# A change to a kernel

A Trainium2 kernel in raw Bass. Each change is traced through the code before it is run; then its result is given, and at the end why.

## The inputs

From the reference program:

~~~python
D_MODEL = 1024
BATCH = 1
SEQ = 256
DEPTH = 1
CHUNK = 64
N_ATTN_HEADS = 8
HEAD_DIM = 64
D_ATTN = N_ATTN_HEADS * HEAD_DIM
D_LRU = D_MODEL - D_ATTN
N_LRU_BLOCKS = 8
LRU_BLOCK = D_LRU // N_LRU_BLOCKS
CONV_WIDTH = 4
LRU_C = 8.0
N_IDX_HEADS = 8
IDX_DIM = 64
TOPK_MAX = 256
Q_BLOCK = 128
NUM_BUCKETS = 32
MAX_DISTANCE = 128
D_FF = 2816
N_MOD = 9
EPS = 1e-6
SPLIT_SIZES = (D_ATTN, D_ATTN, D_ATTN, N_IDX_HEADS * IDX_DIM, IDX_DIM, N_IDX_HEADS, D_LRU, D_LRU)
D_IN = sum(SPLIT_SIZES)
DEPTH_2 = 2
HGRN_WIDTH = D_MODEL // 4
HGRN_HEADS = HGRN_WIDTH // HEAD_DIM
HGRN_KEY_DIM = HEAD_DIM
HGRN_VAL_DIM = HEAD_DIM
HGRN_KEY_WIDTH = HGRN_HEADS * HGRN_KEY_DIM
HGRN_CHUNK = 64
ATTN_WIDTH = 3 * D_MODEL // 8
ATTN_HEADS = ATTN_WIDTH // HEAD_DIM
DILATED_PAIRS = ((128, 1), (512, 4), (2048, 16))
ATTN_BLOCK = 128
MAX_DISTANCE_2 = 2048
SSM_WIDTH = D_MODEL - HGRN_WIDTH - ATTN_WIDTH
SSM_HEADS = SSM_WIDTH // HEAD_DIM
SSM_GROUPS = 2
SSM_STATE = 128
SSM_CONV = 4
def setup_inputs(seed=0):
    out = dict(first_inputs(seed))
    for name, value in second_inputs(seed + 1).items():
        if name != "x":
            out[name + "_2"] = value
    return out
def setup_inputs(seed=0):
    import zlib
    import numpy as np
    out = dict(_drawn_inputs(seed))
    spreads = {}
    factors = {'lru_conv_b': 3.131,
     'lru_b_a': 8.0,
     'lru_b_i': 8.0,
     'hgrn_norm_w_2': 8.0,
     'q_norm_w_2': 8.0,
     'k_norm_w_2': 8.0,
     'rel_bias_2': 5.023,
     'ssm_conv_b_2': 3.081,
     'ssm_d_2': 8.0,
     'ssm_norm_w_2': 3.837,
     'ffn_norm_w_2': 8.0,
     'peer_w_query_2': 3.271,
     'peer_sub_keys_2': 3.271,
     'peer_down_2': 3.576,
     'peer_up_2': 3.219}
    for name, (base, spread) in spreads.items():
        noise = np.random.default_rng([zlib.crc32(name.encode()), seed]).standard_normal(out[name].shape)
        drawn = base * np.exp(spread * noise) if base else spread * noise
        out[name] = jnp.asarray(drawn.astype(out[name].dtype))
    for name, factor in factors.items():
        out[name] = (out[name] * factor).astype(out[name].dtype)
    return out
~~~

## The kernel

This version passes the check below. Parts that the changes do not touch are left out, as marked.

~~~python
from contextlib import ExitStack
import numpy as np
import concourse.bass as bass
from concourse import mybir
F32 = mybir.dt.float32
U32 = mybir.dt.uint32
BF16 = mybir.dt.bfloat16
F32R = mybir.dt.float32r
ALU = mybir.AluOpType
ACT = mybir.ActivationFunctionType
AX = mybir.AxisListType
P = 128
S = 256
TB = S // P
D = 1024
KC = D // P
# ... lines 17 to 19 left out
BANK = 512
# ... lines 21 to 23 left out
N_MOD = 9
HEADS = 8
# ... lines 26 to 28 left out
ADA_SLOTS = 4
ADA_TILES = 4
ABSENT, TAKEN = -3.0e38, -3.3e38
LAYERS = 2
A2 = 6
# ... lines 34 to 36 left out
K16 = 16
# ... lines 38 to 58 left out
FIRST, HOME = {}, []
for _name, _stored, _order in STREAM:
    FIRST[_name] = len(HOME)
# ... lines 62 to 69 left out
def columns(spec):
    at, out = 0, {}
    for name, n in spec:
        out[name] = at
        at += n
    return out, at
SMALL1 = [("b_ada", 72), ("pre_g", 24), ("post_g", 24), ("conv_w", 16), ("conv_b", 4), ("b_a", 4),
          ("b_i", 4), ("lam", 4), ("attn_g", 4), ("lru_g", 4), ("w_idx", 64), ("w_a", 256), ("w_i", 256), ("rel", 8), ("rel2", 6)]
SMALL2 = [("attn_norm", 8), ("ffn_norm", 8), ("mix_g", 8), ("qn", 1), ("kn", 1), ("conv_w", 28), ("conv_b", 7),
# ... lines 79 to 85 stand in the diff
def program(nc, wts, ada, c_row, small1, small2, consts, consts1, x_in, lb_in, normrow, experts, out):
    ctx = ExitStack()
    with ctx:
        def sb(name, shape, dt=F32, stack=ctx):
            return stack.enter_context(nc.sbuf_tensor(name, shape, dt))
        def sem(name):
            return ctx.enter_context(nc.semaphore(name))
        cst = sb("cst", [P, WC])
        x = sb("x", [P, TB, D])
        ring = sb("ring", [P, SLOTS, TILE])
        bias_d0 = sb("bias_d0", [P, A2, P])
        bias_d1 = sb("bias_d1", [P, A2, S])
# ... lines 98 to 101 left out
        PS = ctx.enter_context(nc.psum_tensor("PS", [P, 8, BANK], F32))
        strip_t5 = nc.dram_tensor("strip_t5", (P, HEADS * BANK), F32, kind="Internal").ap()
        strips_one = nc.dram_tensor("strips_one", (HEADS + A2, BANK), F32, kind="Internal").ap()
        strip_dil = nc.dram_tensor("strip_dil", (P, A2 * BANK), F32, kind="Internal").ap()
        def C(name, n=None, rows=P):
            w = dict(CONST)[name]
# ... lines 108 to 114 stand in the diff
            attn_root attn_normed attn_T attn_by_scalar lam_in lam_exp lru_conv lru_gates lru_gates_sig lru_rate lru_decay
            lru_mult_in lru_mult lru_root lru_gelu lru_out lru_sq lru_sumsq lru_merged
            chain_v smalls2_loaded layer_small norm_row_loaded
            in_sq in_root xn_ready xn_T hT_in u_copied hg_T lev_ready lev_done merged cross_copied dt_in dt_exp halo xb_T
            xT_ready conv_done xbc_silu rates_ready qk_sq qk_sums qk_root qk_normed qk_T qk_ready o_done o_sq o_root ssm_in
            ssm_copied cum_in cum_exp cum_T decay_exp w_ready ssm_y y_gated y_sq y_root logits_ready max_ready probs_ready
# ... lines 121 to 123 left out
            out_stored""".split()
# ... lines 125 to 127 left out
        ada_loaded = [sem(f"ada_loaded{i}") for i in range(ADA_SLOTS)]
        one = ExitStack()
        row1 = sb("row1", [P, D], stack=one)
        xn = sb("xn", [P, TB, D], stack=one)
        lgt1 = xn.rearrange("p a n -> p (a n)").rearrange("p (h n) -> p h n", h=HEADS)
        hT = sb("hT", [P, KC, S], stack=one)
# ... lines 134 to 138 left out
        cst1 = sb("cst1", [P, WC1], stack=one)
# ... lines 140 to 143 left out
        modr = sb("modr", [P, 72], stack=one)
        modc = sb("modc", [P, 72], stack=one)
        prea = sb("prea", [P, 24], stack=one)
# ... lines 147 to 156 left out
        cact = sb("cact", [P, D], stack=one)
        bias_t1 = sb("bias_t1", [P, HEADS, S], stack=one)
        scr1 = sb("scr1", [P, 4096], stack=one)
        early = sb("early", [P, ADA_SLOTS * TILE], stack=one)
        ada_ring = early.rearrange("p (a n) -> p a n", a=ADA_SLOTS)
# ... lines 162 to 179 left out
        hot = sb("hot", [P, 32, K16], stack=two)[:, :, :]
# ... lines 181 to 212 left out
        def o1(name, a=0, n=1, rows=P):
            return s1[0:rows, C1[name] + a:C1[name] + a + n]
# ... lines 215 to 240 left out
        def mixer_scalar(act, i):
            l, tb = divmod(i, TB)
            n = P * (tb + 1)
            def chunk(c):
                act.wait_ge(m["tiles_used"], FIRST[f"in_{i}"] + 2 * c + 2)
                return PS[:, c % 2, :]
            yield 1
            if i >= TB:
                act.wait_ge(m["x_added"], i - TB + 1)
            else:
                act.wait_ge(m["x_ready"], 5 + i)
                act.wait_ge(m["smalls2_loaded"], 32)
            if tb == 0:
                act.dma_start(wrow[:, :], normrow[l:l + 1, :].to_broadcast([P, D])).then_inc(m["norm_row_loaded"], 16)
            act.activation(flat(lgt)[:, 0:D], x[:, tb, :], ACT.Square, accum_out=mst[:, 0:1]).then_inc(m["in_sq"], 1)
            act.wait_ge(m["in_sq"], i + 1)
            act.activation(mst[:, 1:2], mst[:, 0:1], ACT.Sqrt, bias=C("eps"), scale=1.0 / D).then_inc(m["in_root"], 1)
            yield 6
            for b in (0, 1):
                act.wait_ge(m["xn_T"], 2 * i + b + 1)
                for c in range(4 * b, 4 * b + 4):
                    last = act.activation(hTm[:, c, :], PS[:, G2 + b, (c % 4) * P:(c % 4 + 1) * P], ACT.Copy,
                                          scale=o2(l, "attn_norm", c))
# ... lines 264 to 273 left out
            act.copy(u[:, 768:1280], a).then_inc(m["u_copied"], 1)
# ... lines 275 to 277 left out
            act.copy(u[:, 1280:1664], a[:, 0:384]).then_inc(m["u_copied"], 1)
            if tb:
                act.copy(xT[:, :, 0:3], xT[:, :, P:P + 3]).then_inc(m["halo"], 1)
# ... lines 281 to 283 left out
            act.activation(dts[:, 18:24], dts[:, 12:18], ACT.Exp, scale=-1.0).then_inc(m["dt_exp"], 1)
# ... lines 285 to 289 left out
            act.copy(xT[:, 4:7, 3:P + 3], PS[:, G5, 0:384].rearrange("p (a n) -> p a n", a=3)).then_inc(m["xT_ready"], 1)
            yield 30
            a = chunk(3)
            act.copy(u[:, 1664:2176], a).then_inc(m["u_copied"], 1)
# ... lines 294 to 296 left out
            act.copy(i_tok[:, tb, :], a[:, 256:512]).then_inc(m["u_copied"], 1)
# ... lines 298 to 305 left out
            if tb:
                yield 43
                act.wait_ge(m["lev_done"], LEV[i] + 9)
                act.copy(Wx.rearrange("p (b n) -> p b n", b=2), PS[:, G2:G2 + 2, 0:256]).then_inc(m["cross_copied"], 1)
            yield 46
            act.wait_ge(m["qk_sums"], i + 1)
            act.activation(mst[:, 16:28], mst[:, 4:16], ACT.Sqrt, bias=C("eps"), scale=1.0 / DH).then_inc(m["qk_root"], 1)
# ... lines 313 to 315 left out
            act.copy(sc[:, 0:256 * (tb + 1)], PS[:, G5, 0:256 * (tb + 1)]).then_inc(m["ssm_copied"], 1)
# ... lines 317 to 323 left out
            act.activation(kT[:, :, tb * P:(tb + 1) * P], PS[:, G2 + 1, 0:384].rearrange("p (a n) -> p a n", a=3), ACT.Copy,
                           scale=o2(l, "kn")).then_inc(m["qk_ready"], 1)
            yield 55
            act.wait_ge(m["o_done"], i + 1)
            for h in range(4):
                act.activation(osq[:, h * DH:(h + 1) * DH], PS[:, 1, h * DH:(h + 1) * DH], ACT.Square,
                               accum_out=mst[:, 28 + h:29 + h]).then_inc(m["o_sq"], 1)
            act.wait_ge(m["o_sq"], 4 * i + 4)
            act.activation(mst[:, 32:36], mst[:, 28:32], ACT.Sqrt, bias=C("eps"), scale=1.0 / DH).then_inc(m["o_root"], 1)
# ... lines 333 to 336 left out
            for h in range(M2):
                last = act.activation(E[:, h, :], PS[:, G4 + h // 3, (h % 3) * P:(h % 3 + 1) * P], ACT.Exp,
                                      bias=dts[:, 60 + h:61 + h])
            last.then_inc(m["decay_exp"], 1)
            def probs(h0, h1, part):
                act.wait_ge(m["max_ready"], 2 * i + part)
                for h in range(h0, h1):
                    last = act.activation(lgt[:, h, 0:n], lgt[:, h, 0:n], ACT.Exp, bias=mst[:, 48 + h:49 + h],
                                          accum_out=mst[:, 54 + h:55 + h])
# ... lines 346 to 353 left out
            act.copy(v_tok[:, tb, :], a[:, 128:512]).then_inc(m["u_copied"], 1)
            yield 69
            act.wait_ge(m["y_gated"], i + 1)
            for g in range(2):
                act.activation(Wx[:, 192 * g:192 * g + 192], mx[:, 640 + 192 * g:832 + 192 * g], ACT.Square,
                               accum_out=mst[:, 36 + g:37 + g]).then_inc(m["y_sq"], 1)
            act.wait_ge(m["y_sq"], 2 * i + 2)
            act.activation(mst[:, 38:40], mst[:, 36:38], ACT.Sqrt, bias=C("eps"), scale=1.0 / 192).then_inc(m["y_root"], 1)
            yield 70
            act.wait_ge(m["pa_T"], 2 * i + 1)
            act.copy(prA[:, 0:4 * n], flat(PS[:, G2:G2 + 2, :])[:, 0:4 * n]).then_inc(m["pa_copied"], 1)
            yield 72
            act.wait_ge(m["pa_T"], 2 * i + 2)
            act.copy(prB[:, 0:2 * n], PS[:, G4, 0:2 * n]).then_inc(m["pa_copied"], 1)
            yield 80
            for b in (0, 1):
                act.wait_ge(m["mix_T"], 2 * i + b + 1)
                for c in range(4 * b, 4 * b + 4):
                    last = act.activation(hTm[:, c, :], PS[:, G2 + b, (c % 4) * P:(c % 4 + 1) * P], ACT.Copy,
                                          scale=o2(l, "mix_g", c))
# ... lines 374 to 376 left out
            act.activation(flat(lgt)[:, 0:D], x[:, tb, :], ACT.Square, accum_out=mst[:, 2:3]).then_inc(m["out_sq"], 1)
            act.wait_ge(m["out_sq"], i + 1)
            act.activation(mst[:, 3:4], mst[:, 2:3], ACT.Sqrt, bias=C("eps"), scale=1.0 / D).then_inc(m["out_root"], 1)
            yield 96
            for b in (0, 1):
                act.wait_ge(m["h_T"], 2 * i + b + 1)
                act.copy(hTm[:, 4 * b:4 * b + 4, :], PS[:, G4 + b, :].rearrange("p (a n) -> p a n", a=4)).then_inc(m["hT_query"], 1)
            for c in range(2):
                yield 101 + 10 * c
                act.wait_ge(m["tiles_used"], FIRST[f"query_{i}"] + 2 * c + 2)
                act.copy(u[:, c * BANK:(c + 1) * BANK], PS[:, c, :]).then_inc(m["q_copied"], 1)
                yield 105 + 10 * c
                act.wait_ge(m["q_T"], 2 * i + c + 1)
                act.copy(u[:, D + c * BANK:D + (c + 1) * BANK], PS[:, G2 + c, :]).then_inc(m["qT_copied"], 1)
# ... lines 391 to 396 left out
        def mixer_tensor(pe, i, tile):
            l, tb = divmod(i, TB)
            n = P * (tb + 1)
            def turn(bank, src, n):
                for c in range(n):
                    last = pe.transpose(PS[:, bank, c * P:(c + 1) * P], src[:, c * P:(c + 1) * P], ident)
                return last
            def weights(name, c, part, n=BANK):
# ... lines 405 to 408 left out
                if part % 2:
                    last.then_inc(m["tiles_used"], 1)
# ... lines 411 to 425 left out
            turn(G2, mx[:, 0:512], 4).then_inc(m["xn_T"], 1)
            turn(G2 + 1, mx[:, 512:1024], 4).then_inc(m["xn_T"], 1)
# ... lines 428 to 445 left out
            turn(G4, u[:, 0:512], 4).then_inc(m["hg_T"], 1)
# ... lines 447 to 472 left out
            turn(G5, u[:, 1280:1664], 3).then_inc(m["xb_T"], 1)
# ... lines 474 to 522 left out
            turn(G2 + 1, u[:, 2048:2432], 3).then_inc(m["qk_T"], 1)
# ... lines 524 to 602 left out
            turn(G2, mx[:, 0:512], 4).then_inc(m["mix_T"], 1)
            turn(G2 + 1, mx[:, 512:1024], 4).then_inc(m["mix_T"], 1)
# ... lines 605 to 613 left out
            turn(G4, htok[:, tb, 0:512], 4).then_inc(m["h_T"], 1)
            turn(G5, htok[:, tb, 512:1024], 4).then_inc(m["h_T"], 1)
# ... lines 616 to 627 left out
            def query_turn(c):
                pe.wait_ge(m["q_copied"], 2 * i + c + 1)
                turn(G2 + c, u[:, c * BANK:(c + 1) * BANK], 4).then_inc(m["q_T"], 1)
# ... lines 631 to 652 left out
        def mixer_vector(v, V, i):
            l, tb = divmod(i, TB)
            n = P * (tb + 1)
            if i == 0:
                V(v.tensor_tensor(lbt[:, 4:6], lbt[:, 2:4], lbt[:, 0:2], ALU.subtract))
                v.sem_inc(m["layer_small"], 1)
# ... lines 659 to 664 stand in the diff
                V(v.memset(xT[:, :, 0:3], 0.0))
            v.wait_ge(m["in_root"], i + 1)
            V(v.reciprocal(mst[:, 1:2], mst[:, 1:2]))
            v.tensor_scalar(mx[:, :], x[:, tb, :], mst[:, 1:2], None, ALU.mult).then_inc(m["xn_ready"], 1)
            q, f, key = HB[:, 0:256], HB[:, 256:512], HB[:, 512:768]
            yield 16
            v.wait_ge(m["hg_T"], i + 1)
            V(v.tensor_copy(HB[:, 0:512], PS[:, G4, :]))
            if l and tb == 0:
                v.wait_ge(m["layer_small"], 2)
                V(v.tensor_scalar(lbt[:, 4:6], lbt[:, 6:8], -1.0, 1.0, ALU.mult, ALU.add))
# ... lines 676 to 680 left out
            v.tensor_scalar(key, f, -1.0, 1.0, ALU.mult, ALU.add).then_inc(m["lev_ready"], 1)
# ... lines 682 to 751 left out
            v.sem_inc(m["conv_done"], 1)
# ... lines 753 to 773 left out
            v.tensor_tensor(flat(lgt)[:, 768:1536].rearrange("p (h n) -> p h n", h=M2), da.unsqueeze(2).to_broadcast([P, M2, P]),
                            C("tri").unsqueeze(1).to_broadcast([P, M2, P]), ALU.mult).then_inc(m["rates_ready"], 1)
# ... lines 776 to 788 left out
            v.sem_inc(m["cum_in"], 1)
# ... lines 790 to 792 left out
            bias = bias_d1 if tb else bias_d0
            def maxima(h0, h1, part):
                v.wait_ge(m["logits_ready"], 2 * i + part)
                for h in range(h0, h1):
                    V.go(v.tensor_tensor_reduce(out=lgt[:, h, 0:n], in0=PS[:, G2 + h % 2, (h - h0) // 2 * n:(h - h0) // 2 * n + n],
                                                in1=bias[:, h, 0:n], scale=1.0, scalar=-3.0e38, op0=ALU.add, op1=ALU.max,
                                                accum_out=mst[:, 42 + h:43 + h]))
# ... lines 800 to 831 left out
            two_ = y.rearrange("p (g d) -> p g d", g=2)
# ... lines 833 to 839 left out
            for h in range(2):
                yield 86 + 4 * h
                v.wait_ge(m["tiles_used"], FIRST[f"out_{i}"] + 2 * h + 2)
# ... lines 843 to 890 left out
        def picks_vector(v, V, i, beside=None, opening=None):
            iota = C("iota")
# ... lines 893 to 902 left out
            def search(g, step):
# ... lines 904 to 929 left out
                elif step == 6:
                    V(v.scalar_tensor_tensor(topf[:, 208:224], topf[:, 176:192], float(NKEYS), topf[:, 192:208],
                                             ALU.mult, ALU.add))
                    if g >= 4:
                        v.wait_ge(m["ups_used"], K16 * (g - 3))
# ... lines 935 to 941 left out
            def dot(u, rr):
                for j in range(ROUND):
                    n = u * K16 + rr * ROUND + j
                    v.wait_ge(rows_loaded[n % RING], 16 * (n // RING + 1))
                    v.tensor_tensor_reduce(out=downs[:, n % RING, :], in0=downs[:, n % RING, :],
                                           in1=htok[:, tb, :], scale=1.0, scalar=0.0, op0=ALU.mult,
                                           op1=ALU.add, accum_out=dots[:, rr % 2, j:j + 1]).then_inc(m["dots_done"], 1)
# ... lines 949 to 955 left out
            def sum_of(i):
                v.wait_ge(m["ups_used"], PICKS * (i + 1))
                v.tensor_tensor(x[:, i % TB, :], x[:, i % TB, :], flat(PS[:, ACC:ACC + 2, :]), ALU.add).then_inc(m["x_added"], 1)
# ... lines 959 to 987 left out
        def picks_pool(pool):
            def gather(l, k, a):
                pool.indirect_dma_start(pairs_of_rows[:, k % RING, :, :].rearrange("p c n -> p (c n)"), None,
                                        experts.rearrange("l e d -> (l e) d"),
                                        bass.IndirectOffsetOnAxis(pick_idx[:, a, k:k + 1], 0),
                                        element_offset=l * NKEYS * NKEYS * 2 * D).then_inc(rows_loaded[k % RING], 16)
            def unit(l, a, it):
# ... lines 995 to 997 left out
                for k in range(K16):
                    if not (opening and k < RING):
                        pool.wait_ge(m["ups_used"], u * K16 + k - RING + 1)
                    if opening and k == RING - 3:
                        pool.wait_ge(m["tiles_used"], LATE[-1] + 1)
                    pool.sem_inc(m["gather_starts"], 1)
                    gather(l, k, a)
            for l in range(LAYERS):
                for a in range(4):
                    unit(l, a, 0)
                with pool.Fori(1, UNITS // 4) as it:
                    for a in range(4):
                        unit(l, a, it)
# ... lines 1011 to 1018 stand in the diff
                sp.dma_start(ring[:, n % SLOTS, 0:w], wts[HOME[n], :, 0:w]).then_inc(tile_loaded[n % SLOTS], 16)
            for tb in range(TB):
                sp.wait_ge(m["x_added"], MIXERS - TB + tb + 1)
                sp.dma_start(out[0, tb * P:(tb + 1) * P, :], x[:, tb, :]).then_inc(m["out_stored"], 16)
            sp.wait_ge(m["out_stored"], 16 * TB)
        @block.gpsimd
        def _(pool):
            for n in range(ADA_SLOTS):
                pool.dma_start(ada_ring[:, n, :], ada[n]).then_inc(ada_loaded[n], 16)
            with pool.Fori(1, N_MOD) as it:
                for j in range(ADA_SLOTS):
                    pool.wait_ge(m["mod_added"], it * 2 * ADA_SLOTS + (2 * (j + 1) - 2 * ADA_SLOTS))
                    pool.dma_start(ada_ring[:, j, :], ada[bass.ds(it * ADA_SLOTS + j, 1)].rearrange("a p n -> (a p) n"))\
                        .then_inc(ada_loaded[j], 16)
# ... lines 1033 to 1041 left out
        def _(act):
            squares = Count(m["sq_done"])
            def mean_square(src, n, col, width, done, out=junk):
                act.activation(out[:, 0:n], src, ACT.Square, accum_out=stat[:, col:col + 1]).then_inc(m["sq_done"], 1)
                act.wait_ge(m["sq_done"], squares.next())
                act.activation(stat[:, col + 1:col + 2], stat[:, col:col + 1], ACT.Sqrt, bias=C("eps"), scale=1.0 / width)\
                    .then_inc(m[done], 1)
            def pre(k, tb):
                if k:
                    act.wait_ge(m["x_ready"], 2 * (k - 1) + tb + 1)
                mean_square(x[:, tb, :], D, 4 * k + 2 * tb, D, "x_root")
            def post(i, tb, done, bank):
                act.wait_ge(m["tiles_used"], done)
# ... lines 1055 to 1062 stand in the diff
                                          scale=prea[:, 8 * k + c:8 * k + c + 1])
                last.then_inc(m["hT_by_scalar"], 1)
            def gain_row(i, bank):
                act.wait_ge(m["rows_summed"], i + 1)
# ... lines 1067 to 1091 stand in the diff
            def ffn(f, name):
                g = FT * f
                n0 = FIRST[name]
                def tile(j, it, first):
                    k = it * 4 + j
                    act.wait_ge(m["tiles_used"], k + (n0 + 1))
                    if not first:
                        act.wait_ge(m["act_ready"], k + (g - 3))
                    act.activation(silu[:, j, :], PS[:, j, 0:S], ACT.Silu).then_inc(m["gate_silu"], 1)
# ... lines 1101 to 1109 left out
            for strip, h0, heads in ((strip_t5, 0, HEADS), (strip_dil, HEADS, A2)):
                act.dma_start(strip, strips_one[h0:h0 + heads, :].rearrange("h n -> (h n)").unsqueeze(0)
                              .to_broadcast([P, heads * BANK])).then_inc(m["strips_spread"], 16)
# ... lines 1113 to 1128 left out
            act.activation(lam[:, 1, :], lam[:, 0, :], ACT.Exp, scale=-1.0).then_inc(m["lam_exp"], 1)
            def proj(t):
                act.wait_ge(m["tiles_used"], (FIRST["in1"] if t < 9 else FIRST["in1b"] - 9) + t + 1)
# ... lines 1132 to 1147 left out
            def relus(part):
                act.wait_ge(m["idx_logits"], part + 1)
                act.wait_ge(m["idx_added"], (0, 8, 12)[part])
                act.activation(relu, flat(PS[:, 2:4, :]), ACT.Relu, scale=DH ** -0.5).then_inc(m["idx_relu"], 1)
# ... lines 1152 to 1156 left out
            act.activation(widx[:, :, :], PS[:, 5, 0:16].rearrange("p (a n) -> p a n", a=TB), ACT.Copy,
                           scale=float(HEADS) ** -0.5).then_inc(m["v_copied"], 1)
# ... lines 1159 to 1170 left out
            for c in range(4):
                act.activation(scr1[:, 3072 + c * S:3072 + (c + 1) * S], scr1[:, 1024 + c * S:1024 + (c + 1) * S], ACT.Exp,
                               scale=lam[:, 6, c:c + 1]).then_inc(m["lru_decay"], 1)
            act.wait_ge(m["lru_decay"], 4)
            for c in range(4):
                act.activation(scr1[:, 1024 + c * S:1024 + (c + 1) * S], scr1[:, 1024 + c * S:1024 + (c + 1) * S], ACT.Tanh,
                               scale=lam[:, 7, c:c + 1]).then_inc(m["lru_decay"], 1)
# ... lines 1178 to 1180 left out
            act.activation(scr1[:, 1024:2048], scr1[:, 1024:2048], ACT.Sqrt).then_inc(m["lru_mult"], 1)
            proj(8)
            def probs(h0, h1, tb, part):
                n = P * (tb + 1)
                act.wait_ge(m["row_max"], part)
                lg = lgt1 if tb else lgt0
                for h in range(h0, h1):
                    last = act.activation(lg[:, h, 0:n], lg[:, h, 0:n], ACT.Exp, bias=nmax[:, 8 * tb + h:8 * tb + h + 1],
                                          accum_out=sums[:, 8 * tb + h:8 * tb + h + 1])
                last.then_inc(m["exp_ready"], 1)
            def turned(part, bank, dst):
                act.wait_ge(m["probs_T"], part)
                act.copy(dst, flat(PS[:, bank:bank + 2, :])).then_inc(m["probs_copied"], 1)
# ... lines 1194 to 1196 left out
            def attn_evacuate(tb):
                act.wait_ge(m["attn_T"], tb + 1)
                for c in range(4):
                    last = act.activation(mT[:, c, tb * P:(tb + 1) * P], PS[:, 4 + tb, c * P:(c + 1) * P], ACT.Copy,
                                          scale=o1("attn_g", c))
                last.then_inc(m["attn_by_scalar"], 1)
            act.wait_ge(m["tiles_used"], FIRST["v1_1"] + 2)
            act.copy(v_sb[:, 1, :], PS[:, 5, :]).then_inc(m["v1_copied"], 1)
# ... lines 1205 to 1217 left out
            act.activation(scr1[:, 2048:3072], scr1[:, 0:1024], ACT.Square).then_inc(m["lru_sq"], 1)
# ... lines 1219 to 1236 left out
        def _(pe):
            def tile(n, it=None):
                pe.wait_ge(tile_loaded[n % SLOTS], 16 * (n // SLOTS + 1) if it is None
                           else it * 16 + 16 * (n // SLOTS + 1))
                return ring[:, n % SLOTS, :]
# ... lines 1242 to 1245 left out
            def channel_tile(w, bank, groups=2):
                for g in range(groups):
                    last = chain(PS[:, bank, g * S:(g + 1) * S],
                                 [(w[:, k * 256 + g * P:k * 256 + (g + 1) * P], hT[:, k, :]) for k in range(KC)])
                return last
            def turn(k, tb):
                pe.wait_ge(m["normed"], 2 * k + tb + 1)
                for half in range(2):
                    for c in range(4):
# ... lines 1255 to 1263 stand in the diff
                                     postc[:, 8 * i + c:8 * i + c + 1].to_broadcast([P, P]), ident, start=True, stop=True)
                last.then_inc(m["rows_summed"], 1)
            def gate_up(f):
                n0, g = FIRST[("gu1", "gu2")[f]], FT * f
                def step(j, it, first):
                    w = tile(n0 + j, None if first else it)
# ... lines 1270 to 1276 stand in the diff
                        step(j, it, False)
                for j in range(FT % 4):
                    step(j, FT // 4, False)
            def tokens(n, src, tb, t, bank, first, last_):
                w = tile(n)
                for k in range(2):
                    for half in range(2):
                        last = pe.matmul(PS[:, bank + half, :], src[:, 2 * t + k, tb * P:(tb + 1) * P],
                                         w[:, k * D + half * BANK:k * D + (half + 1) * BANK],
                                         start=first and k == 0, stop=last_ and k == 1, skip_group_check=True)
                last.then_inc(m["tiles_used"], 1)
            def down(f, tb, t0, t1):
                name = ("dn1", "dn2")[f]
                for t in range(t0, t1):
                    if tb == 0 and t in (0, 10):
# ... lines 1292 to 1317 stand in the diff
                for k in range(k0, k1):
                    w = tile(FIRST[f"v1_{tb}"] + k // 4)
                    last = pe.matmul(PS[:, 4 + tb, :], hT[:, k, tb * P:(tb + 1) * P], w[:, k % 4 * BANK:(k % 4 + 1) * BANK],
                                     start=k == 0, stop=k == KC - 1, skip_group_check=True)
                    if k % 4 == 3:
                        last.then_inc(m["tiles_used"], 1)
                return last
            def index_weights(tb):
                hT_ready(1, tb)
# ... lines 1327 to 1333 left out
            def proj(t):
# ... lines 1335 to 1337 left out
                channel_tile(w, t % 2, 2 if t < 10 else 1).then_inc(m["tiles_used"], 1)
# ... lines 1339 to 1347 left out
            def index(part):
# ... lines 1349 to 1351 left out
                if part:
                    pe.wait_ge(m["idx_relu"], part)
# ... lines 1354 to 1426 left out
            def out_proj(tb, half):
                for t in (0, 1):
                    tokens(FIRST["out1"] + 4 * half + 2 * tb + t, mT, tb, 2 * half + t, 2 * tb, half == t == 0, half == t == 1)
            def attn_turn(tb):
                pe.wait_ge(m["attn_normed"], tb + 1)
                for c in range(4):
                    last = pe.transpose(PS[:, 4 + tb, c * P:(c + 1) * P], attn[:, tb, c * P:(c + 1) * P], ident)
                last.then_inc(m["attn_T"], 1)
            attn_turn(0)
            pe.wait_ge(m["proj_copied"], 11)
# ... lines 1437 to 1442 stand in the diff
            pe.wait_ge(m["attn_by_scalar"], 2)
            out_proj(1, 0)
# ... lines 1445 to 1451 stand in the diff
                turn(2, tb)
            for tb in range(TB):
                hT_ready(2, tb)
            gate_up(1)
            pe.wait_ge(m["rows_ready"], 3)
            down(1, 0, 0, 11)
            def late(t, halves=(0, 1)):
                w = tile(LATE[t])
                for k in halves:
                    for half in range(2):
                        last = pe.matmul(PS[:, 6 + half, :], actT[:, 2 * t + k, P:S], w[:, k * D + half * BANK:k * D + (half + 1) * BANK],
                                         start=t == k == 0, stop=t == 10 and k == 1, skip_group_check=True)
                if 1 in halves:
                    last.then_inc(m["tiles_used"], 1)
# ... lines 1466 to 1471 stand in the diff
            first.to(71)
            late(3, (1,))
            first.to(74)
            late(4, (0,))
            first.to(78)
            late(4, (1,))
# ... lines 1478 to 1482 left out
            pe.wait_ge(m["x_ready"], 6)
# ... lines 1484 to 1487 left out
        def _(v):
            V = Chain(v, m["chain_v"])
            def normalize(k, tb):
                v.wait_ge(m["x_root"], 2 * k + tb + 1)
                r = stat[:, 4 * k + 2 * tb + 1:4 * k + 2 * tb + 2]
                V(v.reciprocal(r, r))
                v.tensor_scalar(xn[:, tb, :], x[:, tb, :], r, None, ALU.mult).then_inc(m["normed"], 1)
            def post(i, tb, bank):
                v.wait_ge(m["y_root_fb"], 2 * i + tb + 1)
                r = stat[:, 13 + 4 * i + 2 * tb:14 + 4 * i + 2 * tb]
                V(v.reciprocal(r, r))
                v.wait_ge(m["rows_ready"], i + 1)
                y = rows[2] if i == 2 and tb else xn[:, tb, :]
# ... lines 1501 to 1507 stand in the diff
                                           ALU.mult, ALU.add)
                last.then_inc(m["hT_by_vector"], 1)
            def chunk_of(j, n):
                q, k = divmod(n, 2)
                v.wait_ge(ada_loaded[q], j * 16 + 16)
                w = ada_ring[:, q, k * D:(k + 1) * D]
                v.tensor_tensor_reduce(out=w, in0=w, in1=cact[:, :], scale=1.0, scalar=0.0, op0=ALU.mult, op1=ALU.add,
                                       accum_out=modr[:, 8 * j + n:8 * j + n + 1]).then_inc(m["mod_added"], 1)
            def ffn_tile(f, j, it):
# ... lines 1517 to 1519 left out
                v.tensor_tensor(dst, silu[:, j, :], PS[:, j, S:2 * S], ALU.mult).then_inc(m["act_ready"], 1)
            def log1p(dst, u, t1, t2):
# ... lines 1522 to 1526 left out
                for k in (15, 13, 11, 9, 7, 5, 3):
                    V(v.scalar_tensor_tensor(dst, dst, 2.0 / k, t2, ALU.add, ALU.mult))
                V(v.scalar_tensor_tensor(dst, dst, 2.0, t1, ALU.add, ALU.mult))
            def pre_columns(s):
                V(v.scalar_tensor_tensor(prea[:, 8 * s:8 * s + 8], modc[:, 24 * s + 8:24 * s + 16], 1.0,
                                         o1("pre_g", 8 * s, 8), ALU.add, ALU.mult))
            def post_columns(s):
                V(v.scalar_tensor_tensor(postc[:, 8 * s:8 * s + 8], modc[:, 24 * s + 16:24 * s + 24],
                                         1.0 if s == 1 else 0.5, o1("post_g", 8 * s, 8), ALU.mult, ALU.mult))
# ... lines 1536 to 1555 stand in the diff
                ffn_tile(0, k % 4, k // 4)
                if k == 18:
                    columns(2, N_MOD)
                    for i in range(3):
                        post_columns(i)
                        if i:
                            pre_columns(i)
                    v.sem_inc(m["post_cols"], 3)
# ... lines 1564 to 1570 left out
            v.tensor_tensor(lam[:, 0, :], o1("lam", 0, 4), lam[:, 2, :], ALU.max).then_inc(m["lam_in"], 1)
# ... lines 1572 to 1576 left out
            v.sem_inc(m["lru_rate"], 1)
            v.wait_ge(m["strips_stored"], 32)
            v.wait_ge(m["chunk_loaded"], 16)
            def conv(c):
# ... lines 1581 to 1586 left out
                v.sem_inc(m["lru_conv"], 1)
            def index(tb):
                n = P * (tb + 1)
                for h in range(HEADS):
                    v.wait_ge(m["idx_relu"], tb + 1 + (tb and h // 4))
                    if h:
                        v.wait_ge(m["idx_added"], tb * HEADS + h)
# ... lines 1594 to 1597 left out
                    v.scalar_tensor_tensor(score[:, h % 2, 0:n], relu[:, a:a + n], widx[:, tb, h:h + 1], prev,
                                           ALU.mult, ALU.add).then_inc(m["idx_added"], 1)
                v.wait_ge(m["idx_added"], HEADS * (tb + 1))
# ... lines 1601 to 1625 left out
            def maxima(h0, h1, tb, bank, part):
                n = P * (tb + 1)
                v.wait_ge(m["bias_masked"], tb + 1)
                v.wait_ge(m["logits_made"], part)
                b = bias_t1 if tb else bias_t0
                for h in range(h0, h1):
                    a = (h - h0) // 2 * n
                    V.go(v.tensor_tensor_reduce(out=(lgt1 if tb else lgt0)[:, h, 0:n], in0=PS[:, bank + h % 2, a:a + n], in1=b[:, h, 0:n], scale=1.0,
                                                scalar=-3.0e38, op0=ALU.add, op1=ALU.max,
                                                accum_out=rmax[:, 8 * tb + h:8 * tb + h + 1]))
# ... lines 1636 to 1638 left out
            def attended(tb):
                v.wait_ge(m["values_summed"], tb + 1)
                V(v.reciprocal(rsum[:, :], sums[:, 8 * tb:8 * tb + 8]))
                v.tensor_tensor(attn[:, tb, :].rearrange("p (h d) -> p h d", h=HEADS), PS[:, 4 + tb, :].rearrange("p (h d) -> p h d", h=HEADS),
                                rsum[:, :].unsqueeze(2).to_broadcast([P, HEADS, DH]), ALU.mult).then_inc(m["attn_scaled"], 1)
# ... lines 1644 to 1676 left out
            v.wait_ge(m["x_ready"], 5)
# ... lines 1678 to 1690 left out
def constants():
    c = np.zeros((P, WC), np.float32)
    c1 = np.zeros((P, WC1), np.float32)
# ... lines 1694 to 1698 left out
    rel = np.arange(BANK) - (S - 1)
    hot = np.zeros((32, BANK))
    hot[buckets_t5(rel), np.arange(BANK)] = 1
    put(c1, CC1, "t5", hot)
    dist = -rel
    hot = np.zeros((33, BANK))
    hot[buckets_dilated(np.maximum(dist, 0)), np.arange(BANK)] = 1
    count = ((dist >= 0) & (dist <= 128)).astype(int) + ((dist >= 0) & (dist % 4 == 0)) + ((dist >= 0) & (dist % 16 == 0))
    hot[32] = np.where(count > 0, np.log(np.maximum(count, 1)), NEG)
# ... lines 1708 to 1716 left out
    put(c, CC, "iota", np.tile(np.arange(K16), (P, 1)))
# ... lines 1718 to 1729 left out
def token_tiles_of(w):
    return w.reshape(-1, 2, P, D).transpose(0, 2, 1, 3).reshape(-1, P, TILE)
def gate_up(g, u):
    both = np.stack([g.reshape(KC, P, FT, P), u.reshape(KC, P, FT, P)], axis=3)
    return both.transpose(2, 1, 0, 3, 4).reshape(FT, P, TILE)
def col(v):
    return v.reshape(-1, P).T
def kernel(**inputs):
    import concourse.bacc as bacc
# ... lines 1739 to 1745 stand in the diff
            w = a["w_in"][0]
            q, k, v, qi, ki, wi, xl, gl = np.split(w, [512, 1024, 1536, 2048, 2112, 2120, 2632], axis=1)
            pad = np.zeros((D, 128), np.float32)
            qk = np.stack([q.reshape(D, 4, P), k.reshape(D, 4, P)], 2).reshape(D, 8 * P)
            ffn += [v.reshape(2, 4, P, 512).transpose(0, 2, 1, 3).reshape(2, P, TILE),
                    channel_tiles(np.concatenate([qi, ki, ki, xl, qk, gl, pad], 1)), token_tiles_of(a["w_out"][0])]
        tiles += ffn
    for l in range(LAYERS):
        w = a["w_in_2"][l]
        hq, hf, hi, hg, aq, ak, av, sz, xbc, sdt = np.split(w, [256, 512, 768, 1024, 1408, 1792, 2176, 2560, 3456], axis=1)
# ... lines 1756 to 1781 left out
    consts, consts1 = constants()
# ... lines 1783 to 1793 left out
~~~

## The check

Each version is built for the chip and then run in the instruction-level simulator with its race detector on. The run must end, and the outputs must be finite and agree with the reference within bounds. A version can fail by a data race, a semaphore race, a deadlock, NaN or inf, wrong values, a read of memory that it has not written, or a refusal by the build. The simulator fills memory that was never written with NaN and refuses most reads of bytes that still belong to an earlier tile.

## Change 1, to the kernel above

~~~diff
--- before.py
+++ after.py
@@ -79,7 +79,9 @@
           ("dt_b", 6), ("a_log", 6), ("d", 6), ("keys", 256)]
 C1, W1 = columns(SMALL1)
 C2, W2 = columns(SMALL2)
-CONST = [("ident", P), ("ones", P), ("tri", P), ("trineg", P), ("hmask", 7 * P), ("iota", K16), ("eps", 1)]
+CONST = [("ident", P), ("eps", 1), ("iota", K16), ("ones", P), ("tri", P), ("trineg", P), ("hmask", 7 * P)]
+EARLY = P + 1 + K16
+WAVE = 3
 CONST1 = [("t5", BANK), ("dil", BANK), ("chunk", TB * S)]
 CC1, WC1 = columns(CONST1)
 CC, WC = columns(CONST)
@@ -108,7 +110,7 @@
             return cst[0:rows, CC[name]:CC[name] + (w if n is None else n)]
         ident = C("ident")
         flat = lambda a: a.rearrange("p a n -> p (a n)")
-        names = """tiles_used x_loaded smalls_loaded consts_loaded strip_loaded x_ready sq_done x_root y_root_fb normed fb_T hT_by_vector
+        names = """first_turned first_cols first_hT tiles_used x_loaded smalls_loaded consts_loaded strip_loaded x_ready sq_done x_root y_root_fb normed fb_T hT_by_vector
             hT_by_scalar c_loaded chunk_loaded c_act mod_added post_cols rows_summed rows_ready strips_summed strips_copied
             strips_stored strips_spread bias_loaded gate_silu act_ready proj_copied v_summed v_copied v1_copied idx_logits idx_relu idx_added
             mask_ready bias_masked logits_made row_max exp_ready probs_T probs_copied values_summed attn_scaled
@@ -659,6 +661,7 @@
                 for k in range(LAYERS):
                     V(v.tensor_scalar(stat[:, 40 + k:41 + k], o2(k, "qn"), DH ** -0.5, None, ALU.mult))
                 V(v.tensor_copy(id16, ident))
+                v.wait_ge(m["consts_loaded"], 32)
                 V(v.tensor_copy(neg16, C("trineg")))
             yield 3
             if tb == 0:
@@ -1011,8 +1014,9 @@
         block = ctx.enter_context(nc.Block())
         @block.sync
         def _(sp):
-            sp.wait_ge(m["mod_added"], 2 * ADA_TILES + 6)
             for n in range(TILES):
+                if n <= WAVE:
+                    sp.wait_ge(m["mod_added"], (1, 5, 9, 14)[n])
                 if n >= SLOTS:
                     sp.wait_ge(m["tiles_used"], n - SLOTS + 1)
                 w = 4 * NARROW if n in PACKED else TILE
@@ -1055,8 +1059,8 @@
                 mean_square(flat(PS[:, bank:bank + 2, :]), D, 12 + 4 * i + 2 * tb, D, "y_root_fb",
                             flat(lgt) if i == 2 and tb else junk)
             def evacuate(k, tb):
-                act.wait_ge(m["post_cols"], (1, 3, 4)[k])
-                act.wait_ge(m["fb_T"], 4 * k + 2 * tb + 2)
+                act.wait_ge(m["post_cols"], k + 1)
+                act.wait_ge(m["fb_T"], 4 * (k - 1) + 2 * tb + 2)
                 for c in range(4, KC):
                     last = act.activation(hT[:, c, tb * P:(tb + 1) * P], PS[:, 2 * tb + 1, (c - 4) * P:(c - 3) * P],
                                           ACT.Identity, bias=modc[:, 24 * k + c:24 * k + c + 1],
@@ -1067,25 +1071,36 @@
                 act.copy(rows[i], flat(PS[:, bank:bank + 2, :])).then_inc(m["rows_ready"], 1)
             act.dma_start(cact[:, :], c_row.to_broadcast([P, D])).then_inc(m["c_loaded"], 16)
             act.dma_start(x[:, :, :], x_in.rearrange("b (t p) d -> p (b t) d", p=P)).then_inc(m["x_loaded"], 16)
+            act.dma_start(cst[:, 0:EARLY], consts[:, 0:EARLY]).then_inc(m["consts_loaded"], 16)
             act.dma_start(s1[:, :], small1).then_inc(m["smalls_loaded"], 16)
-            act.dma_start(cst[:, :], consts).then_inc(m["consts_loaded"], 16)
             act.dma_start(cst1[0:33, 0:2 * BANK], consts1[0:33, 0:2 * BANK]).then_inc(m["strip_loaded"], 16)
             act.wait_ge(m["c_loaded"], 16)
             act.activation(cact[:, :], cact[:, :], ACT.Silu).then_inc(m["c_act"], 1)
+            act.wait_ge(m["x_loaded"], 16)
             act.wait_ge(m["consts_loaded"], 16)
-            act.wait_ge(m["x_loaded"], 16)
             for tb in range(TB):
                 pre(0, tb)
-            act.wait_ge(m["smalls_loaded"], 16)
+            def first_hT(c):
+                act.wait_ge(m["first_cols"], c + 1)
+                act.wait_ge(m["first_turned"], c + 2 - c % 2)
+                act.activation(hT[:, c, :], PS[:, 4 + c // 2, c % 2 * S:(c % 2 + 1) * S], ACT.Identity,
+                               bias=modc[:, c:c + 1], scale=prea[:, c:c + 1]).then_inc(m["first_hT"], 1)
+            def strip(part, rows_):
+                act.wait_ge(m["strips_summed"], part + 1)
+                act.copy(scr1[0:rows_, part * BANK:(part + 1) * BANK], PS[0:rows_, 3, :]).then_inc(m["strips_copied"], 1)
+            for c in range(3):
+                first_hT(c)
+            strip(0, HEADS)
+            first_hT(3)
+            first_hT(4)
+            strip(1, A2)
+            for c in range(5, KC):
+                first_hT(c)
             act.wait_ge(m["mod_added"], 16)
+            act.dma_start(cst[:, EARLY:], consts[:, EARLY:]).then_inc(m["consts_loaded"], 16)
             act.dma_start(cst1[:, 2 * BANK:], consts1[:, 2 * BANK:]).then_inc(m["chunk_loaded"], 16)
             act.dma_start(s2[:, :, :], small2).then_inc(m["smalls2_loaded"], 16)
             act.dma_start(lbt[:, 0:4], lb_in).then_inc(m["smalls2_loaded"], 16)
-            for tb in range(TB):
-                evacuate(0, tb)
-            act.wait_ge(m["strips_summed"], 2)
-            act.copy(scr1[0:HEADS, 0:BANK], PS[0:HEADS, 6, :]).then_inc(m["strips_copied"], 1)
-            act.copy(scr1[0:A2, BANK:2 * BANK], PS[0:A2, 7, :]).then_inc(m["strips_copied"], 1)
             act.wait_ge(m["strips_copied"], 2)
             act.dma_start(strips_one[0:HEADS, :], scr1[0:HEADS, 0:BANK]).then_inc(m["strips_stored"], 16)
             act.dma_start(strips_one[HEADS:HEADS + A2, :], scr1[0:A2, BANK:2 * BANK]).then_inc(m["strips_stored"], 16)
@@ -1255,9 +1270,30 @@
                         last = pe.transpose(PS[:, 2 * tb + half, c * P:(c + 1) * P],
                                             xn[:, tb, (4 * half + c) * P:(4 * half + c + 1) * P], ident)
                     last.then_inc(m["fb_T"], 1)
+            def first_turn():
+                pe.wait_ge(m["normed"], TB)
+                for c in range(KC):
+                    for tb in range(TB):
+                        a = c % 2 * S + tb * P
+                        last = pe.transpose(PS[:, 4 + c // 2, a:a + P], xn[:, tb, c * P:(c + 1) * P], ident)
+                    last.then_inc(m["first_turned"], 1)
+            def wave(j, c0, c1):
+                w = tile(FIRST["gu1"] + j)
+                for c in range(c0, c1):
+                    pe.wait_ge(m["first_hT"], c + 1)
+                    for g in range(2):
+                        last = pe.matmul(PS[:, j, g * S:(g + 1) * S], w[:, c * 256 + g * P:c * 256 + (g + 1) * P], hT[:, c, :],
+                                         start=c == g == 0, stop=c == KC - 1, skip_group_check=True)
+                if c1 == KC:
+                    last.then_inc(m["tiles_used"], 1)
+            def strip(part, name, heads, rows_, hot):
+                if part:
+                    pe.wait_ge(m["strips_copied"], part)
+                pe.matmul(PS[0:heads, 3, :], o1(name, 0, heads, rows_), cst1[0:rows_, CC1[hot]:CC1[hot] + BANK],
+                          start=True, stop=True).then_inc(m["strips_summed"], 1)
             def hT_ready(k, tb):
-                pe.wait_ge(m["hT_by_vector"], 2 * k + tb + 1)
-                pe.wait_ge(m["hT_by_scalar"], 2 * k + tb + 1)
+                pe.wait_ge(m["hT_by_vector"], 2 * (k - 1) + tb + 1)
+                pe.wait_ge(m["hT_by_scalar"], 2 * (k - 1) + tb + 1)
             def gain_row(i, bank):
                 for c in range(KC):
                     last = pe.matmul(PS[:, bank + c // 4, (c % 4) * P:(c % 4 + 1) * P],
@@ -1270,7 +1306,7 @@
                     if not first:
                         pe.wait_ge(m["act_ready"], it * 4 + (g + j - 3))
                     channel_tile(w, j).then_inc(m["tiles_used"], 1)
-                for j in range(4):
+                for j in range(0 if f else WAVE, 4):
                     step(j, 0, True)
                 with pe.Fori(1, FT // 4) as it:
                     for j in range(4):
@@ -1292,26 +1328,31 @@
                         pe.wait_ge(m["act_ready"], FT * (f + 1) - (0 if t else 2))
                     tokens(FIRST[name] + 11 * tb + t, actT, tb, t, 4 + 2 * tb, t == 0, t == 10)
             pe.wait_ge(m["consts_loaded"], 16)
-            for tb in range(TB):
-                turn(0, tb)
+            first_turn()
+            wave(0, 0, 3)
             pe.wait_ge(m["smalls_loaded"], 16)
             pe.wait_ge(m["strip_loaded"], 16)
-            for bank, name, heads, rows_, hot in ((6, "rel", HEADS, 32, "t5"), (7, "rel2", A2, 33, "dil")):
-                pe.matmul(PS[0:heads, bank, :], o1(name, 0, heads, rows_), cst1[0:rows_, CC1[hot]:CC1[hot] + BANK],
-                          start=True, stop=True).then_inc(m["strips_summed"], 1)
-            for tb in range(TB):
-                hT_ready(0, tb)
+            strip(0, "rel", HEADS, 32, "t5")
+            wave(1, 0, 3)
+            for c in (3, 4):
+                wave(0, c, c + 1)
+                wave(1, c, c + 1)
+            strip(1, "rel2", A2, 33, "dil")
+            wave(2, 0, 5)
+            for c in range(5, KC):
+                for j in range(WAVE):
+                    wave(j, c, c + 1)
+            pe.wait_ge(m["strips_copied"], 2)
             gate_up(0)
             down(0, 0, 0, 10)
-            pe.wait_ge(m["post_cols"], 2)
+            pe.wait_ge(m["post_cols"], 1)
             pe.wait_ge(m["act_ready"], FT)
             gain_row(0, 2)
             down(0, 0, 10, 11)
-            pe.wait_ge(m["strips_copied"], 2)
             down(0, 1, 0, 8)
             turn(1, 0)
             down(0, 1, 8, 11)
-            pe.wait_ge(m["post_cols"], 3)
+            pe.wait_ge(m["post_cols"], 2)
             pe.wait_ge(m["rows_ready"], 1)
             gain_row(1, 2)
             def values_of(tb, k0, k1):
@@ -1437,6 +1478,7 @@
             pe.wait_ge(m["attn_by_scalar"], 1)
             out_proj(0, 0)
             pe.wait_ge(m["lru_sq"], 1)
+            pe.wait_ge(m["consts_loaded"], 32)
             chain(PS[:, 6, 0:S], [(C("ones"), scr1[:, 2048 + c * S:2048 + (c + 1) * S]) for c in range(4)])\
                 .then_inc(m["lru_sumsq"], 1)
             attn_turn(1)
@@ -1445,7 +1487,7 @@
             pe.wait_ge(m["lru_merged"], 1)
             out_proj(0, 1)
             out_proj(1, 1)
-            pe.wait_ge(m["post_cols"], 4)
+            pe.wait_ge(m["post_cols"], 3)
             gain_row(2, 4)
             for tb in range(TB):
                 pe.wait_ge(m["x_ready"], 3 + tb)
@@ -1466,6 +1508,7 @@
             for t in range(3):
                 late(t)
             pe.wait_ge(m["smalls2_loaded"], 32)
+            pe.wait_ge(m["consts_loaded"], 32)
             first = Beside(mixer_tensor(pe, 0, tile))
             first.to(63)
             late(3, (0,))
@@ -1501,7 +1544,7 @@
                 V(v.scalar_tensor_tensor(y, flat(PS[:, bank:bank + 2, :]), r, rows[i], ALU.mult, ALU.mult))
                 v.tensor_tensor(x[:, tb, :], x[:, tb, :], y, ALU.add).then_inc(m["x_ready"], 1)
             def evacuate(k, tb):
-                v.wait_ge(m["fb_T"], 4 * k + 2 * tb + 1)
+                v.wait_ge(m["fb_T"], 4 * (k - 1) + 2 * tb + 1)
                 for c in range(4):
                     last = v.tensor_scalar(hT[:, c, tb * P:(tb + 1) * P], PS[:, 2 * tb, c * P:(c + 1) * P],
                                            prea[:, 8 * k + c:8 * k + c + 1], modc[:, 24 * k + c:24 * k + c + 1],
@@ -1536,20 +1579,31 @@
             def columns(j0, j1):
                 v.wait_ge(m["mod_added"], 8 * j1)
                 V(v.tensor_tensor(modc[:, 8 * j0:8 * j1], modr[:, 8 * j0:8 * j1], o1("b_ada", 8 * j0, 8 * (j1 - j0)), ALU.add))
+            def pair_sums(c):
+                v.wait_ge(ada_loaded[c % ADA_SLOTS], 16 * (c // ADA_SLOTS) + 16)
+                for e in range(2):
+                    w = ada_ring[:, c % ADA_SLOTS, e * D:(e + 1) * D]
+                    v.tensor_tensor_reduce(out=w, in0=w, in1=cact[:, :], scale=1.0, scalar=0.0, op0=ALU.mult, op1=ALU.add,
+                                           accum_out=modr[:, 8 * e + c:8 * e + c + 1]).then_inc(m["mod_added"], 1)
+            def pair_columns(c):
+                v.wait_ge(m["mod_added"], 2 * c + 2)
+                two_ = lambda t: t.rearrange("p (e n) -> p e n", e=2)[:, :, c:c + 1]
+                V(v.tensor_tensor(two_(modc[:, 0:16]), two_(modr[:, 0:16]), two_(o1("b_ada", 0, 16)), ALU.add))
+                v.scalar_tensor_tensor(prea[:, c:c + 1], modc[:, 8 + c:9 + c], 1.0, o1("pre_g", c), ALU.add, ALU.mult)\
+                    .then_inc(m["first_cols"], 1)
             v.wait_ge(m["c_act"], 1)
-            for n in range(8):
-                chunk_of(0, n)
+            pair_sums(0)
+            pair_sums(1)
             v.wait_ge(m["x_loaded"], 16)
             for tb in range(TB):
                 normalize(0, tb)
-            for n in range(8):
-                chunk_of(1, n)
             v.wait_ge(m["smalls_loaded"], 16)
-            columns(0, 2)
-            pre_columns(0)
-            v.sem_inc(m["post_cols"], 1)
-            for tb in range(TB):
-                evacuate(0, tb)
+            pair_columns(0)
+            pair_columns(1)
+            for c in range(2, KC):
+                pair_sums(c)
+                pair_columns(c)
+            v.wait_ge(m["first_cols"], KC)
             for k in range(FT):
                 for c in range(16 + 3 * k, min(19 + 3 * k, 8 * N_MOD)):
                     chunk_of(c // 8, c % 8)
@@ -1739,7 +1793,9 @@
     from concourse.bass_utils import run_bass_kernel_spmd
     a = {k: np.asarray(v) for k, v in inputs.items()}
     tiles = []
-    ada = np.concatenate([token_tiles_of(w.T) for w in np.split(a["w_ada"][0], N_MOD, axis=1)], 0)
+    mods = [w.T for w in np.split(a["w_ada"][0], N_MOD, axis=1)]
+    mods[0:2] = [np.stack([w.reshape(KC, P, D) for w in mods[0:2]], 1).reshape(2 * D, D)]
+    ada = np.concatenate([token_tiles_of(w) for w in mods], 0)
     for f in (1, 2):
         ffn = [gate_up(a[f"ffn{f}_w_gate"][0], a[f"ffn{f}_w_up"][0]), token_tiles_of(a[f"ffn{f}_w_down"][0])]
         if f == 1:
~~~

### Trace

1. The hunks in order.
 - CONST is reordered (ident, eps, iota first), and EARLY = 128+1+16 = 145 and WAVE = 3 are added.
 - Semaphores `first_turned`, `first_cols` and `first_hT` are added.
 - Mixer DVE gains a wait for `consts_loaded` 32 before `trineg`.
 - SP gates tiles 0..3 by `mod_added` 1, 5, 9, 14.
 - ACT `evacuate` gets renumbered `post_cols` and `fb_T` waits.
 - ACT prologue: `cst` arrives in two DMAs. `first_hT` reads banks 4-7 and writes `hT`. `strip` reads bank 3 and writes `scr1`.
 - PE gains `first_turn` (banks 4-7), `wave` (banks 0-2) and `strip` (bank 3). `hT_ready` is renumbered.
 - `gate_up(0)` starts at j=3. The PE prologue is rebuilt and `post_cols` waits drop by one.
 - PE waits for `consts_loaded` 32 twice.
 - DVE `evacuate` is renumbered. `pair_sums` and `pair_columns` replace two chunk passes and `evacuate(0)`.
 - Host: the first two `ada` blocks are interleaved.

2. Constants. The first DMA fills `cst[:, 0:145]`; the second fills the rest after ACT passed `consts_loaded` 16 and `mod_added` 16. Can a wait for 16 be met by parts of two DMAs? ACT issues the second only after its own wait for 16, so 16 means the first landed in full. The Trainium skill warns about two DMAs in flight on one semaphore; these two are never in flight together. `put(c, CC, "iota", ...)` places data by name, so the reorder carries to the host.

3. Readers of the late columns. `neg16` from `trineg` waits 32. The `ones` chain on PE waits 32. `mixer_tensor(pe, 0, tile)` is created after a wait for 32. DVE's `tri` use follows the `neg16` wait. Readers of the early columns use `ident`, `eps` and `iota`: PE and ACT wait 16 first, and DVE's `id16` is ordered through `x_root`. Could first-layer DVE code, such as `prev` in `index`, read `trineg`? Those lines are left out; the printed mask is `chunk` in `cst1`, under its own semaphore. No printed late read is uncovered.

4. Ada data. Host: two `w.T` reshaped (8,128,1024), stacked on axis 1, giving rows ordered c, e, p. `token_tiles_of` then makes tile c as [P, e, D], eight tiles; the other seven blocks give 28, total 36 as before. `pair_sums(c)` waits `ada_loaded[c % 4]` for 16*(c//4)+16: c=0 gives slot 0, 16; c=4 gives slot 0, 32; c=7 gives slot 3, 32. Column `8*e+c` puts shift at 0..7 and scale at 8..15, matching `bias=modc[:, c]` and `modc[:, 8+c]` in `prea`. `chunk_of(2,0)` then waits slot 0 for 48, which is tile 8. Correct values.

5. Reuse of ada slots. Pool waits `mod_added` 2 for it=1, j=0, 4 for j=1, 10 for it=2, j=0. Pair c raises the count to 2c+2, so slot 0 is refilled after both reads of tile 0, and again after c=4 (count 10). DVE alone increments it, in FIFO order. Closed.

6. `pair_columns(c)`: it waits `mod_added` 2c+2, which covers both `modr` columns. `smalls_loaded` is waited before `pair_columns(0)`. The `tensor_tensor` operands are [P,2,1], all SBUF from partition 0. The `modc` write goes through `V`, the chain already used before dependent reads such as `reciprocal` then `tensor_scalar`. The `prea` write increments `first_cols`; ACT waits c+1. ACT's column c differs from every later DVE column c' and 8+c'. `pre_columns(1)` writes `prea` 8..15, apart from 0..7.

7. `first_turn`. It waits `normed` 2, which both `normalize` calls meet. Chunk c goes to bank 4 + c//2, columns c%2*256 + tb*128; four blocks fill 512 columns. ACT waits c+2-c%2: c=0 and 1 wait 2, c=2 waits 4, c=7 waits 8. Could ACT read a bank while PE still writes it? No: the count covers both chunks of the bank, and the Trainium skill states that PE writes complete in issue order. The next writer of bank 4, `down(0,0,...)`, follows PE's wait for `first_hT` 8.

8. `wave` accumulation. At c=0, g=0 `start` is true; g=1 has start false. Per the skill, the first clears the whole bank's bits over all four quadrants, so g=1 overwrites 256..511. For c=1..7 both halves add. Strips start groups only in bank 3, so banks 0-2 keep their bits. Weight columns `c*256+g*P` equal those of `channel_tile`.

9. Ring slots. `wave` keeps tiles 0, 1 and 2 live. Is SLOTS large enough? Its line is left out, but `tile` adds it*16 per four-tile trip, with one reload of each slot, so SLOTS is 4. Tile 4 waits `tiles_used` 1, raised by `wave(0)` at c=7, its last use. At c=7 the order j=0,1,2 gives counts 1,2,3; step j=3 gives 4. ACT's `ffn` wait k+1 therefore names the right bank.

10. Bank 3. PE strip(0) writes; ACT waits `strips_summed` 1, copies, increments `strips_copied`; PE strip(1) waits 1; ACT waits 2, copies; PE waits 2 before `gate_up(0)` writes bank 3 at j=3. Each handover has a wait. In ACT, `for strip, h0, heads` later rebinds the name `strip`; both calls come earlier in that function, so they still find the function.

11. Deadlock search. DVE: sums 0 and 1, then `x_root` from ACT, then columns and sums, no PE wait before `first_cols`. SP: count 4 after two sums loads tile 0; tile 1 needs 5 (pair 2), tile 2 needs 9, tile 3 needs 14 (pair 6), all reached without PE. PE: `wave(0,0,3)` needs `first_hT` 3; ACT supplies three before blocking on strip(0). PE then issues strip(0); ACT gives chunks 3 and 4 and blocks on strip(1); PE needs exactly `first_hT` 5 before strip(1). ACT then gives 5..7. No cycle.

12. Renumbering. `post_cols` loses its early 1, leaving one jump to 3; waits become 1,2,3 on PE and k+1 on ACT. `fb_T` loses four, so 4*(k-1) fits k=1,2. `hT_by_*` lose two each, so 2*(k-1) fits; `hT_ready(0)` is no longer called. `normed` and `x_root` keep their counts. Any hidden literal waits on these cannot be checked; the printed users are consistent.

13. Removed waits. ACT no longer waits `smalls_loaded`, yet it reads `attn_g` later. DVE waits it before raising `first_cols`, which ACT waits, so the order holds. The rewrite of `hT` in `evacuate(1)` follows `fb_T` from `turn(1, 0)`, after PE's first-pass reads.

14. Weighing. The riskiest new access is DVE or PE reading late constant columns; every printed one sits behind `consts_loaded` 32, and the next, bank 3 shared by strips and gate tile 3, is closed by `pe.wait_ge(m["strips_copied"], 2)`. No fault was found in printed lines; the remaining doubt lies in first-layer lines left out. The forecast is a pass.

Verdict before the run: it passes the check (chance of passing: 85 in 100).

### Result

The version passed the check. It also gave the right result on a Trainium2 chip.

## Why change 1 passed

A near version failed with a data race:

~~~text
PsumBankConflict: PSUM bank conflict (core 0): Activation READ(PS) and the earlier PE WRITE(PS) both use PSUM bank 4, partitions 0-31, and nothing orders them: the earlier instruction is PE instruction #4 and engine Activation is only synchronized with PE instructions through #2.
Prior Instruction I-4532 :  PE Matmult out=[dt.float32@PS_set+2432:[[4096, 128], [1, 128]]] in=[dt.float32@cst_set:[[1425, 128], [1, 128]], dt.float32@xn_set+1152:[[2048, 128], [1, 128]]] start_tensor_calc=True stop_tensor_calc=True is_transpose=True tile_size=(128, 128) tile_position=(0, 0)  update:S[first_turned]++1
[cut]
~~~

From that version to this one:

~~~diff
--- before.py
+++ after.py
@@ -1083,5 +1083,5 @@
             def first_hT(c):
                 act.wait_ge(m["first_cols"], c + 1)
-                act.wait_ge(m["first_turned"], c + 1)
+                act.wait_ge(m["first_turned"], c + 2 - c % 2)
                 act.activation(hT[:, c, :], PS[:, 4 + c // 2, c % 2 * S:(c % 2 + 1) * S], ACT.Identity,
                                bias=modc[:, c:c + 1], scale=prea[:, c:c + 1]).then_inc(m["first_hT"], 1)
~~~

The tightest place is banks 4–7. `first_turn` puts chunks c and c+1 (c even) into bank `4 + c // 2`, in separate column halves, and ACT drains that bank one chunk at a time. The line that keeps it right is `act.wait_ge(m["first_turned"], c + 2 - c % 2)`: chunks 0 and 1 both wait for 2, chunks 2 and 3 for 4, and chunks 6 and 7 for 8. ACT therefore never opens a bank that PE still has to write.

The near version waited for `c + 1`. For chunk 0 that is 1, raised by PE's second transpose. The message agrees: ACT is "only synchronized with PE instructions through #2", while PE #4 writes. Its output offset 2432 is 4·512 + 384, and its input offset 1152 is 1024 + 128. That is chunk 1, tb 1, in bank 4, columns 384 to 511. ACT's chunk 0 reads columns 0 to 255, so no bytes overlap.

The rule is the PSUM skill page's: two engines on one bank and quadrant at once collide, even at disjoint columns, so the guard goes by bank and quadrant (by bank is the simple version), not by address. The message applies the same rule. At odd c both formulas give the same value, so only even c was exposed. The near version on a chip: not run.

The trace in hindsight. Step 7 decided it: "the count covers both chunks of the bank" is the very property the near version lacked. Step 14 ranked the constant columns and bank 3 above it, though step 7 had already closed the near version's fault.

One slip, in step 11: "count 4 after two sums loads tile 0". Tile 0's gate is 1, so the first sum releases it; 4 is the count after two `pair_sums` calls. The no-cycle finding stands.

Step 3 (first-layer reads of late columns), step 9 (SLOTS inferred as 4) and step 12 (hidden literal waits) rested on left-out lines. The pass settles these for the simulator, and the right result on a chip agrees with it.

To carry over. When a change lets one engine drain a PSUM bank in pieces while PE fills it, check that each wait covers every PE write to that bank and quadrant, except those that themselves wait for the read, not just the columns read.
